# A change to a kernel

A Trainium2 kernel in raw Bass. Each change is traced through the code before it is run; then its result is given, and at the end why.

## The inputs

From the reference program:

~~~python
D_MODEL = 1024
BATCH = 1
SEQ = 512
DEPTH = 1
CHUNK = 64
N_LEFT_CHUNKS = 8
BAND = (N_LEFT_CHUNKS + 1) * CHUNK
A_HEADS = 8
A_HEAD_DIM = 64
A_WIDTH = A_HEADS * A_HEAD_DIM
REL_CLIP = 256
B_HEADS = 8
B_HEAD_DIM = 64
B_WIDTH = B_HEADS * B_HEAD_DIM
IDX_HEADS = 8
IDX_DIM = 32
TOPK_MAX = 256
Q_BLOCK = 128
ROPE_THETA = 500000.0
ROT_DIM_B = B_HEAD_DIM // 4
ROT_DIM_IDX = IDX_DIM // 4
EPS = 1e-6
NEG = -1e30
SPLIT_SIZES = (
    A_WIDTH, A_WIDTH, A_WIDTH, A_WIDTH,
    B_WIDTH, B_HEAD_DIM, B_HEAD_DIM, B_WIDTH,
    IDX_HEADS * IDX_DIM, IDX_DIM, IDX_HEADS,
    D_MODEL, D_MODEL,
)
IN_WIDTH = sum(SPLIT_SIZES)
DEPTH_2 = 2
N_MIXERS = 2
N_A_LAYERS = (DEPTH_2 + 1) // 2
N_B_LAYERS = DEPTH_2 // 2
HG_HEADS = 6
HG_KDIM = 128
HG_VDIM = 128
HG_CHUNK = 64
HG_F = HG_HEADS * HG_KDIM
HG_V = HG_HEADS * HG_VDIM
MLA_HEADS = 6
MLA_Q_LORA = 384
MLA_KV_LORA = 256
MLA_NOPE = 128
MLA_ROPE = 64
MLA_QK = MLA_NOPE + MLA_ROPE
MLA_VDIM = 128
ROPE_THETA_2 = 10000.0
MIX_W = 768
def setup_inputs(seed=0):
    out = dict(first_inputs(seed))
    for name, value in second_inputs(seed + 1).items():
        if name != "x":
            out[name + "_2"] = value
    return out
def setup_inputs(seed=0):
    import zlib
    import numpy as np
    out = dict(_drawn_inputs(seed))
    spreads = {}
    factors = {'norm_gain': 3.452,
     'b_merge': 8.0,
     'rel_bias': 5.569,
     'mix_norm_g_2': 3.402,
     'ffn_norm_g_2': 2.84,
     'mem_norm_g_2': 8.0,
     'mem_q_norm_g_2': 8.0,
     'mem_k_norm_g_2': 8.0,
     'conv_b_2': 2.913,
     'hg_lb_logits_2': 2.902,
     'hg_out_norm_g_2': 4.622,
     'mla_qa_norm_g_2': 8.0,
     'mla_kva_norm_g_2': 8.0,
     'mla_q_norm_g_2': 8.0,
     'mla_k_norm_g_2': 8.0}
    for name, (base, spread) in spreads.items():
        noise = np.random.default_rng([zlib.crc32(name.encode()), seed]).standard_normal(out[name].shape)
        drawn = base * np.exp(spread * noise) if base else spread * noise
        out[name] = __import__('jax').numpy.asarray(drawn.astype(out[name].dtype))
    for name, factor in factors.items():
        out[name] = (out[name] * factor).astype(out[name].dtype)
    return out
~~~

## The kernel

This version passes the check below. Parts that the changes do not touch are left out, as marked.

~~~python
from contextlib import ExitStack
import numpy as np
import concourse.bass as bass
from concourse import mybir
F32 = mybir.dt.float32
F32R = mybir.dt.float32r
I32 = mybir.dt.int32
I8 = mybir.dt.int8
ALU = mybir.AluOpType
ACT = mybir.ActivationFunctionType
P = 128
TOK = 512
NT = TOK // P
# ... lines 14 to 21 left out
DH = 64
# ... lines 23 to 25 left out
MEM = 256
HG = 6
LEVELS = [64, 32, 16, 8, 4, 2, 1]
MLH = 6
FF = 22
RING = 4
SPLIT = 2
# ... lines 33 to 45 left out
        self.done = slabs[-1] + 1
def plan_stream():
    jobs, emptied, n, u = {}, [], 0, 0
# ... lines 49 to 54 left out
        for _ in range(nbank):
# ... lines 56 to 114 left out
JOBS, EMPTIED, NSLAB = plan_stream()
NSLAB = -(-(NSLAB + SPLIT) // RING) * RING
# ... lines 117 to 121 left out
    for group, names, parts, m, nt in (("mk", [f"mk{l}{k}" for l in range(2) for k in range(2)], 1, 2, MEM // P),
                                       ("qm0", ["qm00", "qm01"], 1, 2, NT), ("ho", [f"ho{h}" for h in range(HG)], 1, 1, NT),
                                       ("cq", ["cq"], 3, 1, NT), ("ckv", ["ckv"], 2, 1, NT),
                                       ("qm1", ["qm10", "qm11"], 1, 2, NT), ("qn", [f"qn{h}" for h in range(MLH)], 2, 1, NT),
                                       ("kn", [f"kn{h}" for h in range(MLH)], 1, 1, NT)):
# ... lines 127 to 134 left out
HEADS, GROUPS = plan_heads()
# ... lines 136 to 141 left out
def build(nc, stream, xt_in, memt_in, pars, convp, consts, rope_tabs, toep, masks8, resets, cz_in, pos_in, out):
    with ExitStack() as ctx:
# ... lines 144 to 147 left out
        def bank(name):
            return ctx.enter_context(nc.psum_tensor(name, [P, TOK], F32))
        def sem(name):
            return ctx.enter_context(nc.semaphore(name))
# ... lines 152 to 157 left out
        CONST = at("CONST", [P, 7, P], 80)
        IDENT, ONES, BONES, ROTB, ROTI, ROTM, CHB = (CONST[:, i, :] for i in range(7))
        CZ = at("CZ", [P, TOK], 84)
# ... lines 161 to 163 left out
        SB = at("SB", [P, 2, TOK], 90)
        PB = at("PB", [P, 3, TOK], 94)
        PT = at("PT", [P, 2, TOK], 100)
        SQ = at("SQ", [P, 2, TOK], 104)
        RS = at("RS", [P, TOK], 108)
        TMP = at("TMP", [P, 2, TOK], 110)
        ST = at("ST", [P, 32], 114)
# ... lines 171 to 181 left out
        TP = at("TP", [P, 2, 2, TOK], A0 + 48)
# ... lines 183 to 191 left out
        MB = at("MB", [P, 1152], A0 + 66)
# ... lines 193 to 221 left out
        QN = at("QN", [P, MLH, TOK], A0 + 0)
        KN = at("KN", [P, MLH, TOK], A0 + 16)
        QR = at("QR", [P, 3, TOK], A0 + 32)
        KR = at("KR", [P, 3, TOK], A0 + 38)
        MV = at("MV", [P, NT, MLH * P], A0 + 44)
# ... lines 227 to 233 left out
        CKL = at("CKL", [P, 2, TOK], A0 + 76, F32R)
        COSM = at("COSM", [P, TOK], A0 + 80)
        SINM = at("SINM", [P, TOK], A0 + 82)
# ... lines 237 to 243 stand in the diff
        RB = [TB, OB]
        RH = [RS, SB[:, 1, :]]
        SUMS_AT = {"mk": (SC[0], 0), "qm0": (TB, 0), "ho": (TB, 16), "cq": (SC[0], 0), "ckv": (SC[0], 4),
                   "qm1": (SC[0], 8), "qn": (SC[0], 24), "kn": (SC[0], 48)}
        QN0 = HEADS["qn0"][1][0]
        def square_at(idx):
            if idx < QN0:
                return SQ[:, idx % 2, :]
            return (SQ[:, 0, :], SQ[:, 1, :], PB[:, 0, :], PB[:, 1, :])[(idx - QN0) % 4]
# ... lines 253 to 255 left out
        raw_in = [sem(f"raw_in{i}") for i in range(RING)]
# ... lines 257 to 265 left out
        toep_in = [sem(f"toep_in{i}") for i in range(2)]
# ... lines 267 to 274 left out
        hs_rb = sem("hs_rb")
# ... lines 276 to 286 left out
        ilog_done = sem("ilog_done")
        irelu_done = sem("irelu_done")
        iacc_done = sem("iacc_done")
# ... lines 290 to 295 stand in the diff
        pv_done = sem("pv_done")
        o_out = sem("o_out")
        zb_used = sem("zb_used")
        hs_sq = sem("hs_sq")
        hs_ss = sem("hs_ss")
        hs_std = sem("hs_std")
        hs_done = sem("hs_done")
# ... lines 303 to 320 left out
        dve_chain = sem("dve_chain")
        act_chain = sem("act_chain")
        arena_free = sem("arena_free")
        gain_done = sem("gain_done")
        cv_g = sem("cv_g")
        hg_silu = sem("hg_silu")
# ... lines 327 to 332 stand in the diff
                    for e in range(2):
                        r = slice(DH * e, DH * e + DH)
                        w = P * (i + 1)
                        h = 2 * p + e
                        yield dict(qk=[(QA[r, p, P * i:P * i + P], KA[r, p, 0:w])], w=w,
                                   bias=TP[:, p % 2, e, TOK - w:TOK],
                                   v=[VA[:, s, DH * h:DH * h + DH] for s in range(i + 1)],
                                   bank=OUT2[p % 2], o=OUT2[p % 2][r, P * i:P * i + P], first=(i == 0 and e == 0), last=(i == NT - 1 and e == 1),
                                   kind="a", grp=p)
        def steps_b():
            for p in range(4):
                for i in range(NT):
                    for e in range(2):
# ... lines 346 to 348 left out
                        yield dict(qk=[(QB[r, p, P * i:P * i + P], KBT[r, 0:w])], w=w,
                                   bias=CHB if i == 0 else MB[:, off:off + w],
                                   v=[VB[:, s, :] for s in range(i + 1)],
                                   bank=OUT2[p % 2], o=OUT2[p % 2][r, P * i:P * i + P], first=(i == 0 and e == 0), last=(i == NT - 1 and e == 1),
                                   kind="b", grp=p)
        def steps_m(l):
            q = QM if l == 0 else QM1
            for p in range(2):
                for i in range(NT):
                    for e in range(2):
                        r = slice(DH * e, DH * e + DH)
                        h = 2 * p + e
                        yield dict(qk=[(q[r, p, P * i:P * i + P], MKT[l][r, p, :])], w=MEM,
                                   bias=CZ[:, 0:MEM],
                                   v=[MVT[l][:, s, DH * h:DH * h + DH] for s in range(2)],
# ... lines 364 to 390 stand in the diff
            for k in range(0, KD, 2):
                sp.dma_start(X[:, k, :], xt_in[k]).then_inc(x_in[k], 16)
            for j in range(RING):
                sp.dma_start(RAW[:, j, :], stream[j]).then_inc(raw_in[j], 16)
            for i, t in enumerate((COSI, SINI, COSB, SINB)):
                sp.dma_start(t[:, :], rope_tabs[i]).then_inc(tabs_in, 16)
            sp.dma_start(CZ[:, :], cz_in).then_inc(tabs_in, 16)
            sp.dma_start(CW[:, :, :, :], convp).then_inc(tabs_in, 16)
            with sp.Fori(1, NSLAB // RING) as it:
                for j in range(RING):
                    sp.wait_ge(lo_done, it * RING + (j - RING + 1))
                    sp.dma_start(RAW[:, j, :], stream[bass.ds(it * RING + j, 1)].rearrange("o p n -> (o p) n")
                                 ).then_inc(raw_in[j], 16)
            for m in range(KD):
                sp.wait_ge(dve_emptied, EMPTIED[JOBS[f"dn1{m}"].banks[0]][1])
# ... lines 406 to 408 left out
        def _(pool):
            def low(j, n):
                s = j % SPLIT
                pool.wait_ge(hi_done, n + 1)
                nc.gpsimd.tensor_tensor(WL[:, s, :], RAW[:, j, :], WH[:, s, :].bitcast(F32),
                                        ALU.subtract).then_inc(lo_done, 1)
            def lows(first, end):
                a, b = -(-first // RING), end // RING
                for n in range(first, a * RING):
                    low(n % RING, n)
                with pool.Fori(a, b) as it:
                    for j in range(RING):
# ... lines 421 to 428 stand in the diff
                b = HB[:, h, :]
                for l in range(8):
                    e = SB[:, l % 2, :]
# ... lines 432 to 443 left out
                        bv = b.rearrange("p (n m) -> p n m", m=P)
                        nc.gpsimd.tensor_tensor(e.rearrange("p (n m) -> p n m", m=P),
                                                bv[:, :, P - 1:P].broadcast_to([P, NT, P]), bv, ALU.subtract).then_inc(lv_e, 1)
# ... lines 447 to 453 stand in the diff
            def wait_empty(u):
                if u >= 4:
                    who, c = EMPTIED[u - 4]
                    pe.wait_ge(act_emptied if who == "act" else dve_emptied, c)
            def feature_job(*args, **kw):
                for _ in feature_tiles(*args, **kw):
                    pass
            def feature_tiles(name, hi, lo, n=TOK, xready=None, inputs=None):
                job = JOBS[name]
# ... lines 463 to 535 left out
            def spread(o, src):
                for t in range(src.shape[-1] // P):
                    last = mm(o[:, P * t:P * t + P], src[:, P * t:P * t + P], IDENT, start=True, stop=True)
                return last
            def norm_sum(q, n=TOK):
                pe.wait_ge(acc_done, ACC[q] + (KD - 1 if q in SQB else 1))
                sum_cols(SC[0], PB[:, 0 if q in SQB else 2, 0:n], ONES[:, 0:1]).then_inc(ss_done, 1)
# ... lines 543 to 581 stand in the diff
                    pe.wait_ge(roped, r - 1 if r < 8 else r)
                mm(RB[r % 2 if r < 8 else 0][:, :], mat, src, start=True, stop=True).then_inc(rot_done, 1)
            def emptied(name):
                return act_emptied, EMPTIED[JOBS[name].banks[-1]][1]
            def head_sum(group, a, part=0):
                q0, names, m, nt = GROUPS[group]
                bank_, c0 = SUMS_AT[group]
                idxs = HEADS[names[a]][1]
# ... lines 590 to 594 left out
                if group == "qn":
                    o = bank_[:, c0 + 8 * (a // 2) + (a % 2) * (part == 0):c0 + 8 * (a // 2) + 8]
                    mat = BONES[:, 0:P:DH] if part else mat
                    sum_cols(o, sq, mat, part == 0 and a == 0, part == 1 and a == MLH - 2, 2).then_inc(hs_ss, 1)
                else:
                    sum_cols(o, sq, mat, part == 0, part == len(idxs) - 1).then_inc(hs_ss, 1)
            def head_spread(name, bank_=None):
                q = HEADS[name][0]
                pe.wait_ge(hs_bc, q + 1)
                if q >= 2 and name[:2] != "ho":
                    pe.wait_ge(hs_done, q - 1)
                group = name[:2] if name[:2] in GROUPS else name[:3] if name[:3] in GROUPS else name
                n = P * GROUPS[group][3]
                src = HB[:, int(name[2]), :] if group == "ho" else (RS, RESET)[q % 2] if group == "qm0" else RH[q % 2]
                spread(bank_ if bank_ is not None else (SC[1], OB)[q % 2], src[:, 0:n]).then_inc(hs_rb, 1)
# ... lines 610 to 614 left out
            pe.wait_ge(*emptied("vbiw"))
# ... lines 616 to 645 left out
            for k in range(KD):
                feature_job(f"za{k}", xh, xl)
                if k >= 4:
                    rotate(k, ROTB, QB[:, k - 4, :], emptied(f"qb{k - 4}"))
# ... lines 650 to 656 stand in the diff
                if k == 0:
                    pe.wait_ge(o_out, 8)
                packed_job(f"pab{k}", [(lambda j: YAH[:, j, :], lambda j: YAL[:, j, :]),
# ... lines 660 to 697 left out
            pe.wait_ge(*emptied("hv1"))
            for h in range(HG):
                for l in range(10):
# ... lines 701 to 704 left out
                    if h == HG - 1 and l in (4, 5):
                        pe.wait_ge(*emptied("hg4"))
# ... lines 707 to 726 left out
                    if l == 0:
                        beside = [feature_tiles(fill.pop(0), xh, xl) for _ in range(2 if h < 2 else 1)]
                    for job in beside if l < 8 else ():
                        next(job)
                        if l == 7:
                            next(job, None)
# ... lines 733 to 736 left out
                for i in range(NT):
                    for j in range(i + 1):
                        a = PT[:, h % 2, P * i:P * i + P] if j == i else AX[:, slot[j, i], :]
                        last = mm(OB[:, P * i:P * i + P], HV[:, j, P * h:P * h + P], a, start=(j == 0), stop=(j == i))
# ... lines 741 to 756 stand in the diff
                pe.drain().then_inc(arena_free, 1)
                norm_sum(ni)
                norm_spread(ni)
                ja = JOBS[f"ua{l}_0"]
                s0, u0 = ja.slabs[0], ja.banks[0]
                d0 = EMPTIED[u0 - 4][1]
                with pe.Fori(0, FF // 2) as it:
                    for j in range(4):
                        pe.wait_ge(dve_emptied, it * 4 + (d0 + j))
                        pe.wait_ge(lo_done, it * 4 + (s0 + j + 1))
# ... lines 767 to 777 left out
                s0, u0 = jd.slabs[0], jd.banks[0]
                d0 = EMPTIED[u0 - 4][1]
                with pe.Fori(0, KD // 4) as it:
                    for j in range(4):
                        pe.wait_ge(dve_emptied, it * 4 + (d0 + j))
                        o = DB[(u0 + j) % 4][:, :]
                        for k in range(FF):
                            sl = s0 + 3 * j + k // 8
                            s, c = sl % SPLIT, slice(P * (k % 8), P * (k % 8) + P)
                            if k % 8 == 0:
                                pe.wait_ge(lo_done, it * 12 + (sl + 1))
# ... lines 789 to 834 left out
            pe.wait_ge(hs_done, HEADS["ckv"][0] + 1)
            ukn0, ukn1 = packed_tiles("ukn0", [ckv] * 4), packed_tiles("ukn1", [ckv] * 2)
            uv0, uv1 = token_tiles("uv0", *ckv, 384), token_tiles("uv1", *ckv, 384)
# ... lines 838 to 846 left out
            pe.wait_ge(hs_std, HEADS["qn5"][0] + 1)
            pe.wait_ge(kpe_sq, 1)
            sum_cols(SC[0][:, 72:76], PB[:, 2, :], BONES[:, 0:1]).then_inc(kpe_ss, 1)
# ... lines 850 to 862 left out
            head_spread("qn4")
            key_sums(4, 5)
            turn(1)
            next(uv1)
            head_spread("qn5")
            turn(2)
            for h in range(MLH):
                head_spread(f"kn{h}")
            for job in (ukn1, uv0, uv1):
# ... lines 872 to 880 stand in the diff
            A = nc.scalar.activation
            split_next = [0]
            def high(n, turn=0, turns=0):
                if n >= SPLIT:
                    act.wait_ge(slab_used, turn * turns + (n - SPLIT + 1))
                act.wait_ge(raw_in[n % RING], turn * (16 * turns // RING) + 16 * (n // RING + 1))
                A(WH[:, n % SPLIT, :], RAW[:, n % RING, :], ACT.Copy).then_inc(hi_done, 1)
# ... lines 888 to 891 left out
            def job_ready(name):
                split_past(name)
                act.wait_ge(slab_used, JOBS[name].done)
            def evac(name, dst, func=ACT.Copy, t=0, width=TOK, **kw):
                job_ready(name)
                A(dst, DB[JOBS[name].banks[t] % 4][:, 0:width], func, **kw).then_inc(act_emptied, 1)
            def norm_squares(ni, src, ready, n=TOK, tiles=range(KD)):
                for k in tiles:
# ... lines 900 to 902 left out
                    A(SQ[:, k % 2, 0:n] if k else PB[:, 0, 0:n], src(k), ACT.Square).then_inc(sq_done, 1)
            def norm_std(ni, n=TOK):
# ... lines 905 to 907 left out
                A(NR[:, 0:n // P, 0], SC[0][:, 0:n // P], ACT.Sqrt, scale=1.0 / D, bias=col("eps")).then_inc(std_done, 1)
            def norm_high(ni, n=TOK, halves=None):
                for l, base in halves or ((0, XTB[ni]),):
                    for k in range(KD):
# ... lines 912 to 914 left out
                        A(XH[:, k, n * l:n * l + n], TMP[:, k % 2, 0:n], ACT.Copy).then_inc(xh_done, 1)
# ... lines 916 to 918 left out
            def head_square(idx, src, n=TOK):
# ... lines 920 to 925 left out
                A(square_at(idx)[:, 0:n], src, ACT.Square).then_inc(hs_sq, 1)
            def group_std(group, scale, eps):
                g, names, m, nt = GROUPS[group]
                act.wait_ge(hs_ss, HEADS[names[-1]][1][-1] + 1)
                if group == "kn":
                    act.wait_ge(kn_sum, 1)
                if g >= 2:
                    act.wait_ge(hs_bc, HEADS[list(GROUPS.values())[g - 1][1][0]][0])
                bank_, c = SUMS_AT[group]
                n = m * nt * len(names)
                A(HR[:, g % 2, 0:n, 0], HR[:, g % 2, 0:n, 0] if group == "kn" else bank_[:, c:c + n], ACT.Sqrt, scale=scale,
# ... lines 937 to 960 stand in the diff
            act.dma_start(CONST[:, :, :], consts).then_inc(consts_in, 16)
            norm_squares(0, lambda k: X[:, k, :], lambda k: act.wait_ge(x_in[k], 16))
            for n in range(SPLIT):
                high(n)
            split_next[0] = SPLIT
# ... lines 966 to 968 left out
            A(LBC[:, 0:18], LBC[:, 0:18], ACT.Exp).then_inc(lb_e, 1)
            job_ready("vbiw")
            A(SQ[0:72, 1, :], DB[JOBS["vbiw"].banks[0] % 4][0:72, :], ACT.Copy).then_inc(act_emptied, 1)
# ... lines 972 to 975 left out
            A(VB[:, :, :], turned[:, :, 0:DH], ACT.Copy).then_inc(vb_turned, 1)
# ... lines 977 to 982 left out
            for i in range(1, NT):
                w = P * (i + 1)
                for h in range(IDXH):
# ... lines 986 to 988 left out
                    A(SB[:, n % 2, 0:w], SC[n % 2][:, 0:w], ACT.Relu).then_inc(irelu_done, 1)
# ... lines 990 to 995 left out
            for p in range(2):
                act.dma_start(TP[:, p, :, :], toep[p]).then_inc(toep_in[p], 16)
# ... lines 998 to 1007 left out
            def next_bias(s):
                if s["kind"] == "a" and s["last"] and s["grp"] < 2:
                    act.dma_start(TP[:, s["grp"], :, :], toep[s["grp"] + 2]).then_inc(toep_in[s["grp"]], 16)
# ... lines 1011 to 1107 left out
            def tail(l, ni):
# ... lines 1109 to 1111 left out
                s0, u0, base = ja.slabs[0], ja.banks[0], FF * l
                with act.Fori(0, FF // 2) as it:
                    for jj in range(2):
                        act.wait_ge(cv_g, it * 2 + (base + 2 * l + jj + 1))
                        for e, dst in ((0, SB), (1, PB)):
# ... lines 1117 to 1120 left out
                            A(dst[:, jj, :], DB[(u0 + j) % 4][:, :], ACT.Identity, scale=w[:, 4 * e + 2:4 * e + 3],
                              bias=w[:, 4 * e + 3:4 * e + 4]).then_inc(cv_i, 1)
                        act.wait_ge(dve_emptied, it * 4 + (EMPTIED[u0 + 2 * jj][1]))
                        A(PT[:, jj, :], SB[:, jj, :], ACT.Silu).then_inc(cv_s, 1)
                s0 = JOBS[f"dn{l}0"].slabs[0]
# ... lines 1126 to 1187 left out
        def _(dve):
            V = nc.vector
            chain = [0]
            def link(ins):
                chain[0] += 1
                ins.then_inc(dve_chain, 1)
                dve.wait_ge(dve_chain, chain[0])
# ... lines 1195 to 1205 left out
            def norm(ni, srcs, halfway=None):
# ... lines 1207 to 1214 left out
                for a in range(len(srcs) + 1):
                    if a == KD and halfway is not None:
                        halfway()
                    if a < len(srcs):
                        src, gain, _ = srcs[a]
                        if base + a >= 2:
                            dve.wait_ge(xl_done, base + a - 1)
                        V.scalar_tensor_tensor(TMP[:, a % 2, 0:n], src, gain, SC[1][:, 0:n], ALU.mult, ALU.mult).then_inc(xt_done, 1)
# ... lines 1223 to 1229 left out
            def split_out(hi, lo, src, signal=None):
                link(V.tensor_copy(hi, src))
                last = V.tensor_tensor(lo, src, hi.bitcast(F32), ALU.subtract)
# ... lines 1233 to 1243 left out
            def add_to_x(name, k):
                j = JOBS[name]
                dve.wait_ge(slab_used, j.done)
                V.tensor_tensor(X[:, k, :], X[:, k, :], DB[j.banks[0] % 4][:, :], ALU.add).then_inc(dve_emptied, 1)
# ... lines 1248 to 1250 left out
                if k:
                    last = V.tensor_tensor(PB[:, 2, :], PB[:, 2, :], sq, ALU.add)
                    link(last) if k < KD - 1 else last.then_inc(acc_done, 1)
            def group_roots(group):
                g, names, m, nt = GROUPS[group]
                dve.wait_ge(hs_std, HEADS[names[-1]][0] + 1)
                n = m * nt * len(names)
                link(V.reciprocal(HR[:, g % 2, 0:n, 0], HR[:, g % 2, 0:n, 0]))
            def head_copy(group, a, dst=None):
# ... lines 1260 to 1266 left out
                c = slice(w * a, w * a + w)
                if group == "qn":
                    c = slice(8 * (a // 2) + a % 2, 8 * (a // 2) + 8, 2)
                V.tensor_copy(dst[:, 0:P * nt].rearrange("p (t n) -> p t n", n=P // m),
                              HR[:, g % 2, c, :].broadcast_to([P, w, P // m])).then_inc(hs_bc, 1)
            def head_root(name, n=TOK):
                q = HEADS[name][0]
# ... lines 1274 to 1280 stand in the diff
                    t = p
                    link(V.tensor_tensor(TMP[:, 0, :], src, gate[:, p, :], ALU.mult))
                    src = TMP[:, 0, :]
                    yield
                else:
                    hi, lo, t = {"m0": (YH, YL, 6 + p), "m1": (YH1, YL1, 6 + p), "l": (YH1, YL1, p)}[s["kind"]]
                link(V.tensor_copy(hi[:, t, :], src))
                yield
                V.tensor_tensor(lo[:, t, :], src, hi[:, t, :].bitcast(F32), ALU.subtract).then_inc(o_out, 1)
                if src is not s["bank"]:
# ... lines 1291 to 1327 stand in the diff
            mx, lb, om = LBC[:, 18:24], LBC[:, 24:30], LBC[:, 30:36]
            link(V.tensor_tensor(mx, lg[0], lg[1], ALU.max))
            link(V.tensor_tensor(mx, mx, lg[2], ALU.max))
# ... lines 1331 to 1346 left out
            for i in range(1, NT):
                w = P * (i + 1)
                sc = MB[:, off:off + w]
                for h in range(IDXH):
                    dve.wait_ge(irelu_done, n + 1)
                    wt = IW[:, i, h:h + 1]
                    if h == 0:
                        V.tensor_scalar(sc, SB[:, n % 2, 0:w], wt, None, ALU.mult).then_inc(iacc_done, 1)
                    else:
                        dve.wait_ge(iacc_done, n)
                        V.scalar_tensor_tensor(sc, SB[:, n % 2, 0:w], wt, sc, ALU.mult, ALU.add).then_inc(iacc_done, 1)
# ... lines 1358 to 1373 left out
            dve.wait_ge(o_out, 8)
            for k in range(KD):
                j = JOBS[f"pab{k}"]
                dve.wait_ge(slab_used, j.done)
                V.tensor_tensor(TMP[:, 0, :], DB[j.banks[0] % 4][:, :], ZA[:, k, :], ALU.mult).then_inc(dve_emptied, 1)
                dve.wait_ge(act_emptied, EMPTIED[JOBS[f"zb{k}"].banks[0]][1])
                V.tensor_tensor(TMP[:, 1, :], DB[j.banks[1] % 4][:, :], SQ[:, k % 2, :], ALU.mult).then_inc(dve_emptied, 1)
# ... lines 1381 to 1475 left out
            def head_outputs():
                dve.wait_ge(hg_silu, 2)
                group_roots("ho")
                for h in range(HG):
                    head_copy("ho", h, HB[:, h, :])
                    yield
                for h in range(HG):
                    dve.wait_ge(hs_rb, HEADS[f"ho{h}"][0] + 1)
                    r = DB[h % 4][:, :]
                    link(V.scalar_tensor_tensor(TMP[:, 0, :], HQ[:, h, :], col("onorm"), r, ALU.mult, ALU.mult))
                    yield
                    link(V.tensor_tensor(TMP[:, 1, :], TMP[:, 0, :], HGT[:, h, :], ALU.mult))
                    yield
                    link(V.tensor_copy(YH[:, h, :], TMP[:, 1, :]))
                    yield
                    V.tensor_tensor(YL[:, h, :], TMP[:, 1, :], YH[:, h, :].bitcast(F32), ALU.subtract).then_inc(hs_done, 1)
                    dve.wait_ge(hs_done, HEADS[f"ho{h}"][0] + 1)
                    yield
# ... lines 1494 to 1496 left out
            def tail(l, ni, gain):
# ... lines 1498 to 1505 left out
                with dve.Fori(0, FF // 2) as it:
                    for jj in range(2):
                        pair = it * 2 + (base + jj)
                        for e, dst in ((0, SB), (1, PB)):
# ... lines 1510 to 1512 left out
                            dve.wait_ge(cv_i, it * 4 + (2 * base + j + 1))
                            V.scalar_tensor_tensor(y[:, 1:TOK], u[:, 0:TOK - 1], w[:, 4 * e + 1:4 * e + 2], y[:, 1:TOK],
                                                   ALU.mult, ALU.add).then_inc(dve_chain, 1)
                            dve.wait_ge(dve_chain, it * 6 + (c0 + 3 * jj + e + 1))
                            V.scalar_tensor_tensor(y[:, 2:TOK], u[:, 0:TOK - 2], w[:, 4 * e:4 * e + 1], y[:, 2:TOK],
                                                   ALU.mult, ALU.add).then_inc(dve_emptied, 1)
                        dve.wait_ge(dve_emptied, it * 4 + (d0 + 2 * jj + 1))
                        dve.wait_ge(cv_s, pair + 1)
                        V.tensor_tensor(TMP[:, jj, :], PT[:, jj, :], PB[:, jj, :], ALU.mult).then_inc(cv_g, 1)
                        dve.wait_ge(cv_g, pair + (2 * l + 3))
# ... lines 1523 to 1525 left out
                        dve.wait_ge(dve_chain, it * 6 + (c0 + 3 * jj + 3))
# ... lines 1527 to 1529 left out
                s0, u0, c1 = jd.slabs[0], jd.banks[0], chain[0] + 1
                link(V.memset(PB[:, 2, :], 0.0))
                with dve.Fori(0, KD // 4) as it:
                    for j in range(4):
                        dve.wait_ge(slab_used, it * 12 + (s0 + 3 * j + 3))
                        x = X[:, bass.ds(it * 4 + j, 1), :].rearrange("p o n -> p (o n)")
                        V.tensor_tensor(x, x, DB[(u0 + j) % 4][:, :], ALU.add).then_inc(dve_emptied, 1)
                        if l == 0:
                            dve.wait_ge(dve_emptied, it * 4 + EMPTIED[u0 + j][1])
                            V.tensor_tensor(PB[:, 1, :], x, x, ALU.mult).then_inc(dve_chain, 1)
# ... lines 1540 to 1748 left out
    return dict(stream=stream, xt=xt, memt=memt, pars=pars, convp=convp, consts=consts, rope=rope_tabs,
                toep=toep, masks8=masks8, resets=resets, cz=cz, pos=f["positions_2"][0].astype(np.int32))
def kernel(**inputs):
# ... lines 1752 to 1755 left out
    for name, a in host_layout(inputs).items():
        a = np.ascontiguousarray(a)
        arrays[f"in_{name}_dram"] = a
        args.append(nc.dram_tensor(f"in_{name}_dram", a.shape, mybir.dt.from_np(a.dtype), kind="ExternalInput").ap())
# ... lines 1760 to 1764 left out
~~~

## The check

Each version is built for the chip and then run in the instruction-level simulator with its race detector on. The run must end, and the outputs must be finite and agree with the reference within bounds. A version can fail by a data race, a semaphore race, a deadlock, NaN or inf, wrong values, a read of memory that it has not written, or a refusal by the build. The simulator fills memory that was never written with NaN and refuses most reads of bytes that still belong to an earlier tile.

## Change 1, to the kernel above

~~~diff
--- before.py
+++ after.py
@@ -237,7 +237,8 @@
         POSI = at("POSI", [P, TOK], A0 + 84, I32)
         KPR = at("KPR", [P, TOK], A0 + 60)
         HALF = [slice(0, DH), slice(DH, P)]
-        DB = [bank(f"DB{i}") for i in range(4)]
+        DBS = ctx.enter_context(nc.psum_tensor("DB", [P, 4, TOK], F32))
+        DB = [DBS[:, i, :] for i in range(4)]
         SC = [bank(f"SC{i}") for i in range(2)]
         TB = bank("TB")
         OB = bank("OB")
@@ -290,6 +291,7 @@
         qk_done = sem("qk_done")
         bm_done = sem("bm_done")
         exp_done = sem("exp_done")
+        sums_done = sem("sums_done")
         nrm_done = sem("nrm_done")
         tr_done = sem("tr_done")
         pt_done = sem("pt_done")
@@ -327,6 +329,15 @@
         reset_ready = sem("reset_ready")
         out_done = sem("out_done")
         OUT2 = (OB, DB[3])
+        SCORE = {"ab": (SC[0], SC[1], TB, DB[2]), "m0": (SC[0], SC[1], TB, DB[0]),
+                 "l": (SC[0], SC[1], TB, DB[2]), "m1": (SC[0], SC[1], TB, DB[0])}
+        SHIFT = (SB[:, 0, :], SB[:, 1, :], SQ[:, 0, :], SQ[:, 1, :])
+        PROB = (PB[:, 0, :], PB[:, 1, :], PB[:, 2, :], RS[:, :])
+        GROUP0 = {"a": 0, "b": 4, "m0": 8, "l": 10, "m1": 16}
+        def flipped(s):
+            if s["kind"][0] == "m":
+                return DB[1].rearrange("p (e w) -> p e w", e=2), PT[:, 0, :].rearrange("p (e w) -> p e w", e=2)
+            return DBS[:, 0:2, 0:s["w"]], PT[:, :, 0:s["w"]]
         def steps_a():
             for p in range(4):
                 for i in range(NT):
@@ -364,27 +375,28 @@
                                    bank=OB, o=OB[r, P * i:P * i + P], first=(i == 0 and e == 0), last=(i == NT - 1 and e == 1),
                                    kind=f"m{l}", grp=p)
         def steps_l():
-            for h in range(MLH):
-                r = slice(DH * (h % 2), DH * (h % 2) + DH)
+            for j in range(0, MLH, 2):
                 for i in range(NT):
-                    w = P * (i + 1)
-                    yield dict(qk=[(QN[:, h, P * i:P * i + P], KN[:, h, 0:w]),
-                                   (QR[r, h // 2, P * i:P * i + P], KR[r, h // 2, 0:w])], w=w,
-                               bias=CZ[:, TOK - w:TOK],
-                               v=[MV[:, s, P * h:P * h + P] for s in range(i + 1)],
-                               bank=OUT2[h % 2], o=OUT2[h % 2][:, P * i:P * i + P], first=(i == 0), last=(i == NT - 1),
-                               kind="l", grp=h)
-        segments, g, grp = {}, 0, 0
+                    for e in range(2):
+                        h, r = j + e, HALF[e]
+                        w = P * (i + 1)
+                        yield dict(qk=[(QN[:, h, P * i:P * i + P], KN[:, h, 0:w]),
+                                       (QR[r, h // 2, P * i:P * i + P], KR[r, h // 2, 0:w])], w=w,
+                                   bias=CZ[:, TOK - w:TOK],
+                                   v=[MV[:, s, P * h:P * h + P] for s in range(i + 1)],
+                                   bank=OUT2[e], o=OUT2[e][:, P * i:P * i + P], first=(i == 0), last=(i == NT - 1),
+                                   kind="l", grp=h)
+        segments, g = {}, 0
         for name, it in (("ab", list(steps_a()) + list(steps_b())), ("m0", list(steps_m(0))),
                          ("l", list(steps_l())), ("m1", list(steps_m(1)))):
             for s in it:
-                s["g"], s["group"] = g, grp
+                s["g"], s["group"] = g, GROUP0[s["kind"]] + s["grp"]
+                s["score"] = SCORE[name][g % 4]
                 g += 1
-                grp += s["last"]
             two, first_group = name in ("ab", "l"), it[0]["group"]
             for s in it:
                 s["left"] = s["group"] - (two and s["group"] > first_group)
-            segments[name] = it
+            segments[name] = list(zip(it[0::2], it[1::2]))
         block = ctx.enter_context(nc.Block())
         @block.sync
         def _(sp):
@@ -421,8 +433,17 @@
                         low(j, it * RING + j)
                 for n in range(b * RING, end):
                     low(n % RING, n)
+            def attention(seg):
+                for pair in seg:
+                    for s in pair:
+                        g = s["g"]
+                        pool.wait_ge(sums_done, g + 1)
+                        p = PROB[g % 4][:, 0:s["w"]]
+                        nc.gpsimd.tensor_scalar(p, p, ST[:, 16 + g % 4:17 + g % 4], None, ALU.mult).then_inc(nrm_done, 1)
             s0 = JOBS["qm00"].slabs[0]
-            lows(0, s0 + 2)
+            lows(0, JOBS["za7"].done + SPLIT)
+            attention(segments["ab"])
+            lows(JOBS["za7"].done + SPLIT, s0 + 2)
             slabs = [[], [2, 3], [4, 5], [6], [7], [8]]
             pool.wait_ge(decays_ready, 1)
             for h in range(HG):
@@ -447,7 +468,12 @@
                     if l == 1:
                         for n in slabs[h]:
                             low((s0 + n) % RING, s0 + n)
-            lows(s0 + 9, NSLAB)
+            low((s0 + 9) % RING, s0 + 9)
+            attention(segments["m0"])
+            lows(s0 + 10, JOBS["uv1"].done + SPLIT)
+            attention(segments["l"])
+            attention(segments["m1"])
+            lows(JOBS["uv1"].done + SPLIT, NSLAB)
         @block.tensor
         def _(pe):
             mm = nc.tensor.matmul
@@ -543,39 +569,43 @@
             def norm_spread(q, n=TOK):
                 pe.wait_ge(rs_ready, q + 1)
                 spread(SC[1], RS[:, 0:n]).then_inc(rs_spread, 1)
-            def attention(seg, tb_read=None, beside=None, bank_free=None):
+            def attention(seg, banks_read, beside=None):
                 n = len(seg)
-                for k in range(n + 3):
-                    if beside is not None and k >= 3 and k % 2 == 1:
+                for wait in banks_read:
+                    pe.wait_ge(*wait)
+                for k in range(n + 2):
+                    if beside is not None and k >= 2:
                         next(beside, None)
                     if k < n:
-                        s = seg[k]
-                        if s["g"] >= 2:
-                            pe.wait_ge(bm_done, s["g"] - 1)
-                        for a, (l, r) in enumerate(s["qk"]):
-                            last = mm(SC[s["g"] % 2][:, 0:s["w"]], l, r, start=(a == 0), stop=(a == len(s["qk"]) - 1))
-                        last.then_inc(qk_done, 1)
+                        pair = seg[k]
+                        if pair[0]["g"] >= 4:
+                            pe.wait_ge(bm_done, pair[1]["g"] - 3)
+                        for a in range(len(pair[0]["qk"])):
+                            for s in pair:
+                                last = mm(s["score"][:, 0:s["w"]], *s["qk"][a], start=(a == 0), stop=(a == len(s["qk"]) - 1))
+                                if a == len(s["qk"]) - 1:
+                                    last.then_inc(qk_done, 1)
                     if 2 <= k < n + 2:
-                        s = seg[k - 2]
-                        if tb_read is not None and k == 2:
-                            pe.wait_ge(*tb_read)
-                        pe.wait_ge(nrm_done, s["g"] + 1)
-                        if s["g"]:
-                            pe.wait_ge(pt_done, s["g"])
-                        for t in range(s["w"] // P):
-                            last = nc.tensor.transpose(TB[:, P * t:P * t + P], PB[:, s["g"] % 3, P * t:P * t + P], IDENT)
+                        pair = seg[k - 2]
+                        pe.wait_ge(pt_done, pair[0]["g"] // 2 + 1)
+                        if pair[0]["first"] and pair[1]["left"]:
+                            pe.wait_ge(o_out, pair[1]["left"])
+                        nv = len(pair[0]["v"])
+                        _, pt = flipped(pair[0])
+                        for t in range(nv):
+                            for e, s in enumerate(pair):
+                                last = mm(s["o"], s["v"][t], pt[:, e, P * t:P * t + P], start=(t == 0), stop=(t == nv - 1))
+                        last.then_inc(pv_done, 1)
+                    if 1 <= k < n + 1:
+                        pair = seg[k - 1]
+                        if pair[0]["g"]:
+                            pe.wait_ge(pt_done, pair[0]["g"] // 2)
+                        tb, _ = flipped(pair[0])
+                        for e, s in enumerate(pair):
+                            pe.wait_ge(nrm_done, s["g"] + 1)
+                            for t in range(s["w"] // P):
+                                last = nc.tensor.transpose(tb[:, e, P * t:P * t + P], PROB[s["g"] % 4][:, P * t:P * t + P], IDENT)
                         last.then_inc(tr_done, 1)
-                    if 3 <= k < n + 3:
-                        s = seg[k - 3]
-                        pe.wait_ge(pt_done, s["g"] + 1)
-                        if s["first"] and s["left"]:
-                            pe.wait_ge(o_out, s["left"])
-                        if s["first"] and k < 40 and bank_free is not None:
-                            pe.wait_ge(*bank_free)
-                        nv = s["w"] // P
-                        for t in range(nv):
-                            last = mm(s["o"], s["v"][t], PT[:, s["g"] % 2, P * t:P * t + P], start=(t == 0), stop=(t == nv - 1))
-                        last.then_inc(pv_done, 1)
             def rotate(r, mat, src, ready):
                 pe.wait_ge(*ready)
                 if r >= 2:
@@ -650,7 +680,7 @@
             pe.wait_ge(roped, 8)
             pe.wait_ge(irelu_done, n)
             pe.wait_ge(*emptied("va"))
-            attention(segments["ab"], bank_free=emptied("za7"))
+            attention(segments["ab"], [emptied("za7")])
             assert JOBS["zb0"].banks[0] % 4 != 3
             for k in range(KD):
                 feature_job(f"zb{k}", xh, xl)
@@ -741,16 +771,15 @@
                 last.then_inc(ho_mm, 1)
             assert not fill
             def head_spreads():
-                pe.wait_ge(*emptied("hg5"))
                 for h in range(HG):
-                    if h >= 4:
-                        pe.wait_ge(hs_done, HEADS[f"ho{h - 4}"][0] + 1)
-                    head_spread(f"ho{h}", DB[h % 4])
+                    if h >= 2:
+                        pe.wait_ge(hs_done, HEADS[f"ho{h - 2}"][0] + 1)
+                    head_spread(f"ho{h}", DB[2 + h % 2])
                     yield
             head_sum("ho", HG - 2)
             head_sum("ho", HG - 1)
             pe.wait_ge(hs_done, HEADS["qm01"][0] + 1)
-            attention(segments["m0"], (hs_std, HEADS["ho5"][0] + 1), head_spreads())
+            attention(segments["m0"], [emptied("hg5"), (hs_std, HEADS["ho5"][0] + 1)], head_spreads())
             def tail(l, hi, lo, ni, inputs):
                 for k in range(KD):
                     feature_job(f"wo{l}{k}", hi, lo, inputs=inputs if k == 0 else None)
@@ -872,9 +901,8 @@
                 next(job, None)
             pe.wait_ge(roped, 12)
             pe.wait_ge(hs_done, HEADS["kn5"][0] + 1)
-            pe.wait_ge(*emptied("uv1"))
-            attention(segments["l"])
-            attention(segments["m1"])
+            attention(segments["l"], [emptied("uv1")])
+            attention(segments["m1"], [(pt_done, segments["m1"][0][0]["g"] // 2)])
             tail(1, lambda j: YH1[:, j, :], lambda j: YL1[:, j, :], 6, lambda j: (o_out, j + 11))
         @block.scalar
         def _(act):
@@ -937,24 +965,24 @@
                   bias=col("eps", eps)).then_inc(hs_std, len(names))
             def attention(seg, after=None):
                 n = len(seg)
-                for k in range(n + 2):
-                    if k >= 2:
-                        s = seg[k - 2]
-                        g = s["g"]
-                        act.wait_ge(tr_done, g + 1)
-                        if g >= 2:
-                            act.wait_ge(pv_done, g - 1)
-                        A(PT[:, g % 2, 0:s["w"]], TB[:, 0:s["w"]], ACT.Copy).then_inc(pt_done, 1)
+                for k in range(n + 1):
                     if k < n:
-                        s = seg[k]
-                        g = s["g"]
-                        act.wait_ge(bm_done, g + 1)
-                        if g >= 3:
-                            act.wait_ge(tr_done, g - 2)
-                        A(PB[:, g % 3, 0:s["w"]], SB[:, g % 2, 0:s["w"]], ACT.Exp, scale=-1.0,
-                          bias=ST[:, g % 4:g % 4 + 1], accum_out=ST[:, 8 + g % 4:9 + g % 4]).then_inc(exp_done, 1)
-                        if after is not None:
-                            after(s)
+                        for s in seg[k]:
+                            g = s["g"]
+                            act.wait_ge(bm_done, g + 1)
+                            if g >= 4:
+                                act.wait_ge(tr_done, g // 2 - 1)
+                            A(PROB[g % 4][:, 0:s["w"]], SHIFT[g % 4][:, 0:s["w"]], ACT.Exp, scale=-1.0,
+                              bias=ST[:, g % 4:g % 4 + 1], accum_out=ST[:, 8 + g % 4:9 + g % 4]).then_inc(exp_done, 1)
+                            if after is not None:
+                                after(s)
+                    if k >= 1:
+                        s = seg[k - 1][0]
+                        act.wait_ge(tr_done, s["g"] // 2 + 1)
+                        if s["g"]:
+                            act.wait_ge(pv_done, s["g"] // 2)
+                        tb, pt = flipped(s)
+                        A(pt, tb, ACT.Copy).then_inc(pt_done, 1)
             for k in range(1, KD, 2):
                 act.dma_start(X[:, k, :], xt_in[k]).then_inc(x_in[k], 16)
             act.dma_start(PAR[:, :], pars).then_inc(consts_in, 16)
@@ -1274,7 +1302,7 @@
                 dve.wait_ge(hs_rb, q + 1)
                 return (SC[1], OB)[q % 2][:, 0:n]
             def group_out(s):
-                dve.wait_ge(pv_done, s["g"] + 1)
+                dve.wait_ge(pv_done, s["g"] // 2 + 1)
                 p, src = s["grp"], s["bank"][:, :]
                 if s["kind"] in "ab":
                     gate, hi, lo = (GA, YAH, YAL) if s["kind"] == "a" else (GB, YBH, YBL)
@@ -1291,37 +1319,38 @@
                     dve.wait_ge(o_out, s["group"] + 1)
             def attention(seg, beside=None):
                 n, leaving = len(seg), []
-                for k in range(n + 4):
-                    for _ in range(2 if beside is not None and k >= 2 else 0):
+                def root(s):
+                    g = s["g"]
+                    dve.wait_ge(exp_done, g + 1)
+                    V.reciprocal(ST[:, 16 + g % 4:17 + g % 4], ST[:, 8 + g % 4:9 + g % 4]).then_inc(sums_done, 1)
+                for k in range(n + 3):
+                    for _ in range(4 if beside is not None and k >= 2 else 0):
                         next(beside, None)
+                    if 1 <= k <= n:
+                        root(seg[k - 1][1])
                     if k < n:
-                        s = seg[k]
-                        g = s["g"]
-                        if s["kind"] == "a" and s["first"]:
-                            dve.wait_ge(toep_in[s["grp"] % 2], 16 * (1 + s["grp"] // 2))
-                        dve.wait_ge(qk_done, g + 1)
-                        if g >= 2:
-                            dve.wait_ge(exp_done, g - 1)
-                        V.tensor_tensor_reduce(out=SB[:, g % 2, 0:s["w"]], in0=SC[g % 2][:, 0:s["w"]], in1=s["bias"],
-                                               scale=-1.0, scalar=3.0e38, op0=ALU.add, op1=ALU.min,
-                                               accum_out=ST[:, g % 4:g % 4 + 1]).then_inc(bm_done, 1)
-                    if 1 <= k <= n:
-                        s = seg[k - 1]
-                        g = s["g"]
-                        dve.wait_ge(exp_done, g + 1)
-                        link(V.reciprocal(ST[:, 16 + g % 4:17 + g % 4], ST[:, 8 + g % 4:9 + g % 4]))
-                        V.tensor_scalar(PB[:, g % 3, 0:s["w"]], PB[:, g % 3, 0:s["w"]], ST[:, 16 + g % 4:17 + g % 4],
-                                        None, ALU.mult).then_inc(nrm_done, 1)
-                    if k >= 4 and seg[k - 4]["last"]:
-                        leaving.append(group_out(seg[k - 4]))
-                    while leaving and seg[0]["kind"][0] == "m" and next(leaving[0], "left") != "left":
+                        for s in seg[k]:
+                            g = s["g"]
+                            if s["kind"] == "a" and s["first"]:
+                                dve.wait_ge(toep_in[s["grp"] % 2], 16 * (1 + s["grp"] // 2))
+                            dve.wait_ge(qk_done, g + 1)
+                            if g >= 4:
+                                dve.wait_ge(exp_done, g - 3)
+                            V.tensor_tensor_reduce(out=SHIFT[g % 4][:, 0:s["w"]], in0=s["score"][:, 0:s["w"]], in1=s["bias"],
+                                                   scale=-1.0, scalar=3.0e38, op0=ALU.add, op1=ALU.min,
+                                                   accum_out=ST[:, g % 4:g % 4 + 1]).then_inc(bm_done, 1)
+                        root(seg[k][0])
+                    if k >= 3:
+                        leaving += [group_out(s) for s in seg[k - 3] if s["last"]]
+                    while leaving and seg[0][0]["kind"][0] == "m" and next(leaving[0], "left") != "left":
                         pass
-                    if leaving and next(leaving[0], "left") == "left":
-                        leaving.pop(0)
+                    for _ in range(2):
+                        if leaving and next(leaving[0], "left") == "left":
+                            leaving.pop(0)
                 for group in leaving:
                     for _ in group:
                         pass
-                dve.wait_ge(tr_done, seg[-1]["g"] + 1)
+                dve.wait_ge(tr_done, seg[-1][0]["g"] // 2 + 1)
             x_norm(0, "norm_gain")
             c0 = COLS["lb"][0]
             lg = [PAR[:, c0 + HG * j:c0 + HG * j + HG] for j in range(3)]
~~~

### Trace

1. Hunks in order.
- The four DB banks become views of one PSUM tensor DBS [P,4,TOK].
- Semaphore `sums_done` is added.
- SCORE, SHIFT, PROB, GROUP0 and `flipped` place four score banks, four shift buffers, four probability buffers, and the transposes in DB[0:2] ("ab", "l") or DB[1] ("m").
- `steps_l` interleaves two heads, and segments become lists of pairs.
- The Pool gains `attention` (the normalising multiply) and its `lows` calls are resplit.
- PE attention works on pairs. `head_spreads` writes `DB[2 + h % 2]` and waits two heads back.
- The PE calls pass waits for the banks. ACT attention handles pairs.
- `group_out` counts `pv_done` per pair. DVE attention works on pairs, with four `beside` steps a trip and two leaving steps a trip.

2. PSUM space: DBS is 4 x 512 x 4 = 8192 bytes, four banks. SC takes two, TB and OB one each, which makes eight. Each matmul or transpose still writes one bank: `tb[:, e, ...]` selects DB[e], or one half of DB[1]. The Pool's operands are PROB and ST, both SBUF, so its lack of PSUM access is respected.

3. Are the four rotating buffers guarded? Score g+4 follows `pe.wait_ge(bm_done, pair[1]["g"] - 3)`: for pair (4,5) that is 2, so scores 0 and 1 have been consumed. SHIFT reuse by g=4 waits exp_done 1. PROB reuse by g=4 waits tr_done 1, the whole of pair 0. ST[16+g%4] is rewritten only after exp_done of g+4, which follows tr_done, nrm_done and so the Pool's read of g. Those lines close it.

4. The single PT buffer: ACT's copy of pair q waits pv_done q, meaning pairs 0..q-1 are multiplied. PE's transposes of pair q wait pt_done q, so the flip bank has been copied out. On PE the PV of pair k-2 precedes the transposes of pair k-1. No cycle appears there.

5. Accumulation: in "ab" and "m" the two heads of a pair write different partition halves, hence different quadrants. In "l" they write OB and DB[3]. The interleaved starts therefore do not clear each other's bits.

6. Bank entry: "ab" waits emptied("za7") before DB[0:3]; "m0" waits emptied("hg5") and hs_std before TB and DB[0:2]; "m1" waits pt_done before reusing DB[0:2]. The internals of `split_past` are left out, so the Pool's new slab boundaries are not fully checkable.

7. In m0, who reads what `head_spreads` writes? PE now runs `head_spread(f"ho{h}", DB[2 + h % 2])`: heads 0 to 5 go to banks 2,3,2,3,2,3. The consumer, `head_outputs`, still has `r = DB[h % 4][:, :]`, and no hunk touches it: it reads banks 0,1,2,3,0,1. Only heads 2 and 3 agree. Heads 0, 1, 4 and 5 read score or transpose banks.

8. Is the stray read of DB[0] ordered against PE by some other wait? m0 starts at g=64, so SCORE gives DB[0] to g=67, 71, 75, 79. On DVE, k=2 runs `beside` steps 1-4 and k=3 runs steps 5-8. Six steps are `head_copy`, so step 7, in trip k=3, waits hs_rb for ho0 and reads DB[0]. PE writes g=71 into DB[0] at its trip k=3 (pair 70,71) after bm_done reaches 68, which DVE gave at its k=1.
PE's other waits before that write include hs_bc of ho0 and ho1 (DVE steps 1 and 2), pt_done of pair 0, and nrm_done of 66 and 67, whose last root is issued in DVE's k=2. None follows step 7.
In the other direction, step 7 waits only hs_rb of ho0, raised in PE's k=2. So PE's matmul into DB[0] and DVE's read of DB[0] have no order: the same bank, both on all partitions. The Trainium skill's PSUM page says that such a pair of engines on one bank and quadrant raises a collision.

9. Head 1's read of DB[1], step 11 in DVE's k=4, likewise lies beside PE's transposes and ACT's copies on that bank. Whatever the timing, heads 0, 1, 4 and 5 multiply by what the score or transpose banks hold instead of their normalising roots, so YH and YL would be wrong too.

10. Do the spreads deadlock? ho2 on PE k=4 waits hs_done of ho0, given by step 10 in DVE's k=4, which needs only scores through pair 3. ho3 on PE k=5 waits ho1, step 14 in DVE's k=5. This proceeds.

11. Segment "l": groups 10 and 11 end together at pair 3. PE at k=6 issues scores of pair 6, then for PV of pair 4 (groups 12,13) waits o_out >= 13-1 = 12. DVE at k=6 appends both groups but runs two leaving steps, both on `leaving[0]`: the copy, then the subtraction. o_out becomes 11.
DVE's k=7 then waits qk_done for pair 7, which PE issues only at k=7, beyond its blocked wait. The while loop that would empty `leaving` runs only for kind "m". By the printed lines this is a hang.

12. In "ab" a pair's two heads share a group, and groups alternate OB and DB[3] with four trips between, so two steps a trip suffice. The hang belongs to "l" alone.

13. Ranking: m0 runs before l. The unordered PE write and DVE read of DB[0] are met first, on every schedule, as no semaphore orders them. Wrong values follow in m0's side work, and the hang in "l" comes later if execution continues. The forecast is a data race on a PSUM bank in m0, with the hang as the chief alternative.

Verdict before the run: it fails with a data race (chance of passing: 3 in 100).

### Result

The version failed with a data race.

~~~text
PsumBankConflict: PSUM bank conflict (core 0): DVE READ(DB) and the earlier PE WRITE(DB) both use PSUM bank 0, partitions 0-31, and nothing orders them: the earlier instruction is PE instruction #3148 and engine DVE is only synchronized with PE instructions through #3134.
Prior Instruction I-4513 :  PE Matmult out=[dt.float32@DB_set:[[2048, 128], [1, 256]]] in=[dt.float32@MKT0_96_set+32768:[[512, 64], [1, 256]], dt.float32@QM_107_set+65920:[[1024, 64], [1, 128]]] start_tensor_calc=True stop_tensor_calc=True tile_size=(64, 128) tile_position=(64, 0)  update:S[qk_done]++1
Current Instruction I-10735 : DVE TensorScalarPtr wait:S[hs_rb]>=7 out=[dt.float32@TMP_65_set:[[1024, 128], [1, 512]]] in=[dt.float32@HQ_104_set:[[3072, 128], [1, 512]], dt.float32@PAR_57_set+102:[[116, 128], [1, 1]], dt.float32@DB_set:[[2048, 128], [1, 512]]] op0=AluOpType.mult reverse0=False op1=AluOpType.mult reverse1=False apply_transpose=False is_tensor_scalar_addr=False is_scalar_tensor_tensor=True is_tensor_tensor_scan=False negate_second_output=False  update:S[dve_chain]++1
~~~

## Trying a fix

Steps 7 and 8 found this: the DVE read of `DB` bank 0 waiting `hs_rb` >= 7 is head 0's in `head_outputs`, and PE #3148 writes g=71's scores there. The reader must use `DB[2 + h % 2]`. Step 11's hang in "l" needs four leaving steps.

~~~diff
--- before.py
+++ after.py
@@ -1345,5 +1345,5 @@
                     while leaving and seg[0][0]["kind"][0] == "m" and next(leaving[0], "left") != "left":
                         pass
-                    for _ in range(2):
+                    for _ in range(4):
                         if leaving and next(leaving[0], "left") == "left":
                             leaving.pop(0)
@@ -1511,5 +1511,5 @@
                 for h in range(HG):
                     dve.wait_ge(hs_rb, HEADS[f"ho{h}"][0] + 1)
-                    r = DB[h % 4][:, :]
+                    r = DB[2 + h % 2][:, :]
                     link(V.scalar_tensor_tensor(TMP[:, 0, :], HQ[:, h, :], col("onorm"), r, ALU.mult, ALU.mult))
                     yield
~~~

Each spread is now read from the bank PE wrote, and `hs_done` two heads back guards its reuse. Head 5's read precedes DVE's last root, so PE leaves m0 after it. Four leaving steps finish groups 10 and 11 in trip 6, giving `o_out` 12 before trip 7. A pass is likelier than not; the Pool's slab boundaries before "l" and the left-out buffer uses there remain the risk, since no run has reached them. Chance of passing: 77 in 100.

The patched version passed the check.

The pass confirms both edits together; neither was tested alone, and the patched version was not run on a chip. The race is cured: the reader takes the bank that `hs_rb` covers. No run showed the hang in "l"; it rests on the count. The pass also bears out the slab boundaries that the try left as a risk. `range(4)` also applies to "ab", giving up the spread of a group's three output steps over two trips. No other printed line reads a bank that the change moved away from it.

## Why change 1 failed

The deciding rule, from the message, is that two engines on one PSUM bank and quadrant must be ordered. Before change 1 both sides used `DB[h % 4]`, and m0 scored in SC, transposed in TB and gathered its output in OB, so no attention step touched those banks.

A chip would be harmed: the Trainium skill's PSUM page has such an overlap raise a collision and return wrong data, and the value read is wrong in any case.

The trace in hindsight. The forecast was right. Step 8 decided it, after step 7 found the mismatched bank. Its counts hold: the read falls in DVE's k=3, and bm_done 68 is given at DVE's k=1.

Step 6 rested on the left-out internals of `split_past`; the patched version's pass settles that doubt for the simulator.

The hang of step 11 also follows from the printed lines, but it was not run, since the race came first.

To carry over. When a change moves the PSUM banks that one engine fills for another, check the consumer's bank expression even outside the diff, for each index. When two groups come to end in one trip, count the output steps left before the next wait on them.
